# Convolution, state-space and two attention layers over 512 tokens

A Trainium2 kernel in Tile, and a series of changes to it. Each change is traced through the code, then its result is given.

The kernel streams weight blocks from HBM, splits each into a high and a low F32R part, and multiplies them on TensorE against activations that are split the same way. PSUM tiles come from `PM` and `PX`, wide SBUF tiles from `A` (tag "A"), and narrower ones from `F` (tags "Fe", "Fc" and "Fs"). A first stage runs a gated convolution, a chunked state-space scan over four chunks of 128 tokens, and a feed-forward block. Two layers of windowed attention with sinks and an MLP follow. Side work is written as generators that `tick` advances between matmuls. Data order comes from the scheduler's tracking of tile accesses, and `first` chains the first writes of each tag.

## The kernel

This version passes the check below. Parts that the changes do not touch are left out, as marked.

~~~python
from contextlib import ExitStack
import numpy as np
import concourse.bass as bass
import concourse.tile as tile
from concourse import mybir
from concourse._compat import with_exitstack
F32 = mybir.dt.float32
F32R = mybir.dt.float32r
BF16 = mybir.dt.bfloat16
I32 = mybir.dt.int32
AF = mybir.ActivationFunctionType
ALU = mybir.AluOpType
AX = mybir.AxisListType
PSUM = bass.MemoryType.PSUM
ALPHA = float(2.0 ** 0.25)
SHUF = list(range(8, 16)) + list(range(0, 8)) + list(range(16, 32))
VEC = [
    ("ln_in_g", 0, 8), ("ln_in_b", 0, 8), ("conv_dw_w", 0, 248), ("conv_dw_b", 0, 8),
    ("conv_ln_g", 0, 8), ("conv_ln_b", 0, 8), ("ssm_conv_w", 0, 96), ("ssm_conv_b", 0, 24),
    ("ssm_norm_w", 0, 16), ("ssm_d", 0, 16), ("ssm_dt_bias", 0, 1), ("ssm_a_log", 0, 1),
    ("ln1_g", 0, 8), ("ln1_b", 0, 8), ("ffn_dw_w", 0, 132), ("ffn_dw_b", 0, 44),
    ("ln2_g", 0, 8), ("ln2_b", 0, 8),
# ... lines 23 to 27 left out
VOFF = {}
NV = 0
# ... lines 30 to 32 left out
C_ID, C_ONE = 0, 128
C_COS, C_SIN = 256, 256 + 528
NC32 = 256 + 2 * 528
B_ID, B_SSD, B_ATT, B_SEL = 0, 128, 256, 512
# ... lines 37 to 39 left out
SEGX = [(16, 256, 128, 2), (272, 256, 128, 2)]
CH = 16
NBLK = 8 * 72 + 64 + 128 + 64 + 8 * 44 + 22 * 12 + 2 * (8 * 18 + 64 + 8 * 32 + 32 * 8 + 16 * 4)
NCHUNK = (NBLK + CH - 1) // CH
class Weights:
    def __init__(self, g, src, order):
        self.g, self.src, self.order = g, src, order
        self.raw, self.units, self.held = {}, {}, set()
        self.loaded = self.done = 0
    def hold(self, skip, n):
        u = (len(self.order) + 7) // 8 + skip
        assert u >= self.done, (u, self.done)
        self.held |= set(range(u, u + n))
    def load(self, parts):
        g, c = self.g, self.loaded
        self.loaded += 1
        r = self.raw[c] = g.wraw.tile([128, 2, 8, 128], F32, tag="raw", name="raw")
        src = self.src[c].rearrange("p (u k m) -> p u k m", u=2, k=8)
        n = 2 // parts
        for i in range(0, 2, n):
            g.dma(g.nc.sync, r[:, i:i + n], src[:, i:i + n])
            yield
    def _ahead(self, unit):
# ... lines 63 to 66 left out
        while self.done < min(2 * self.loaded, unit + (HAH if self.done in self.held else AHEAD)):
# ... lines 68 to 71 left out
            else:
                hi = g.whi.tile([128, 8, 128], F32R, tag="whi", name="whi")
                lo = g.wlo.tile([128, 8, 128], F32R, tag="wlo", name="wlo")
# ... lines 75 to 92 left out
def block_kernel(ctx, tc, xin, meta, wst, wdt, vec, c32, c16, out, order):
# ... lines 94 to 96 left out
    pool = lambda n, b, **k: ctx.enter_context(tc.tile_pool(name=n, bufs=b, **k))
# ... lines 98 to 103 left out
    def A(name, dt=F32R):
        return new(pa, [128, 2, 528], dt, "A", name)
    def F(name, dt=F32):
        tag = FTAG.get(name, "Fe")
        return new(pfs[tag], [128, 528], dt, tag, name)
    turn = {"side": True, "pm": 0, "px": 0}
    def PM(name="pm"):
        turn["pm"] += 1
        z = not turn["side"] and turn["pm"] % 3 == 0
        return new(pz if z else pm, [128, 512], F32, "pz" if z else "pm", name)
    def PX(name="px"):
        turn["px"] += 1
        z = turn["side"] and turn["px"] % 2 == 0
        return new(pz if z else px, [128, 512], F32, "pz" if z else "px", name)
    def S(shape, name, dt=F32):
        return sm.tile(shape, dt, tag=name, name=name)
    DEP = mybir.DependencyInfo(mybir.DependencyClass.NoSync, mybir.DependencyReason.DATA)
    tags, taken, last_in = {}, set(), {}
    def new(pool_, shape, dt, tag, name):
        t = pool_.tile(shape, dt, tag=tag, name=name)
        tags[t.tensor.name] = tag
        return t
    def first(r, o):
        n = o.tensor.name
        if n in tags and n not in taken:
            taken.add(n)
            tag = tags[n]
            if tag in last_in:
                tc.add_manual_dep(r.ins, last_in[tag], DEP, reason="slot order")
            last_in[tag] = r.ins.name
        return r
    def tt(o, a, b, op):
        return first(nc.vector.tensor_tensor(o, a, b, op=op), o)
    def stt(o, a, c, b, op0, op1):
        return first(nc.vector.scalar_tensor_tensor(o, a, c, b, op0=op0, op1=op1), o)
    def ts(o, a, c, d, **k):
        return first(nc.vector.tensor_scalar(o, a, c, d, **k), o)
    def act(o, a, f, **k):
        return first(nc.scalar.activation(o, a, f, **k), o)
    def acopy(o, a):
        return first(nc.scalar.copy(o, a), o)
    def mmul(o, a, b, start, stop):
        r = first(nc.tensor.matmul(o, a, b, start=start, stop=stop), o)
        return r
    def transpose(o, a, i):
        return first(nc.tensor.transpose(o, a, i), o)
    def dma(q, o, a):
        return first(q.dma_start(o, a), o)
    def memset(o, v):
        return first(nc.vector.memset(o, v), o)
# ... lines 154 to 156 left out
    def start(gen, every=0):
        t = [gen, every, every / 2]
        if every:
            tasks.append(t)
        else:
            finish(t)
        return t
    def finish(t):
        for _ in t[0]:
            pass
        if t in tasks:
            tasks.remove(t)
    def tick():
        for t in list(tasks):
            t[2] += 1
            while t[2] >= t[1]:
                t[2] -= t[1]
                if next(t[0], tasks) is tasks:
                    tasks.remove(t)
                    break
    cc = const.tile([128, C_COS], F32, tag="cc", name="cc")
    cb16 = const.tile([128, NC16], BF16, tag="cb16", name="cb16")
    vv = const.tile([128, NV], F32, tag="vv", name="vv")
# ... lines 180 to 197 left out
    def V(name, i=0, l=0):
        o = VOFF[name, l] + i
        return vv[:, o:o + 1]
    mhalf = const.tile([128, 4], F32, tag="mhalf", name="mhalf")
    nc.vector.memset(mhalf, -0.5)
    def rsqrt(v, p, n):
        y = S([128, 4], "rs_y")[:p, :n]
        nc.gpsimd.tensor_tensor(y, v, mhalf[:p, :n], op=ALU.pow)
        return y
    def colsum(acc, tk, nt):
        ps = PX("pcs")
        with tc.high_priority(offset=-LATE):
            for j in range(nt):
                mmul(ps[:tk, j:j + 1], acc[:, j * tk:(j + 1) * tk], ones[:, 0:1], start=True,
                     stop=True)
        return ps[:tk, :nt]
    def meansq(acc, tk, nt, width, eps):
        ps = colsum(acc, tk, nt)
        v = S([128, 4], "msv")[:tk, :nt]
        if isinstance(eps, float):
            ts(v, ps, 1.0 / width, eps, op0=ALU.mult, op1=ALU.add)
        else:
            stt(v, ps, 1.0 / width, eps, op0=ALU.mult, op1=ALU.add)
        return v
    def rstd_bcast(acc, tk, nt, width, eps):
        v = meansq(acc, tk, nt, width, eps)
        r = rsqrt(v, tk, nt)
        ps = PX("pbc")
        with tc.high_priority(offset=-LATE2):
            for j in range(nt):
                mmul(ps[:, j * tk:(j + 1) * tk], r[:, j:j + 1].to_broadcast([tk, 128]),
                     ident[:tk, :tk], start=True, stop=True)
        return ps[:, 0:nt * tk]
    def split(dst, src):
        acopy(dst[0], src)
        tt(dst[1], src, dst[0].bitcast(F32), op=ALU.subtract)
    def gemm(acts, name, segs, mt, kt0=0):
        pss = [PM() for _ in segs]
        n = len(acts)
        for k in range(n):
            hi, lo = ws.take((name, kt0 + k, mt))
            for p, (c0, cn) in zip(pss, segs):
                mmul(p[:, :cn], hi, acts[k][:, 0, c0:c0 + cn], start=(k == 0), stop=False)
                mmul(p[:, :cn], hi, acts[k][:, 1, c0:c0 + cn], start=False, stop=False)
            for p, (c0, cn) in zip(pss, segs):
                mmul(p[:, :cn], lo, acts[k][:, 0, c0:c0 + cn], start=False, stop=(k == n - 1))
            tick()
        return [p[:, :cn] for p, (c0, cn) in zip(pss, segs)]
    def gemm_ko(acts, name, ms):
        pss = [PM() for _ in ms]
        for k, x in enumerate(acts):
            for m, p in zip(ms, pss):
                hi, lo = ws.take((name, k, m))
                mmul(p, hi, x[:, 0, 0:512], start=(k == 0), stop=False)
                mmul(p, hi, x[:, 1, 0:512], start=False, stop=False)
                mmul(p, lo, x[:, 0, 0:512], start=False, stop=(k == len(acts) - 1))
        return pss
    def gemm_ab(acts, name, ms, segs, evac, then=None, kt0=0, first=None, again=False, bank=False,
                ko=False):
        n = len(acts)
        blk, pss = {}, {}
        def part(m, si, ks):
            c0, cn = segs[si][:2]
            if bank:
                if m not in pss:
                    pss[m] = PM()
                p = pss[m][:, si * cn:(si + 1) * cn]
            else:
                if (m, si) not in pss:
                    pss[m, si] = PM()
                p = pss[m, si][:, :cn]
            for k in ks:
                if (m, k) not in blk or again:
                    blk[m, k] = ws.take((name, kt0 + k, m))
                hi, lo = blk[m, k]
                mmul(p, hi, acts[k][:, 0, c0:c0 + cn], start=(k == 0), stop=False)
                mmul(p, hi, acts[k][:, 1, c0:c0 + cn], start=False, stop=False)
                mmul(p, lo, acts[k][:, 0, c0:c0 + cn], start=False, stop=(k == n - 1))
                tick()
            if ks[-1] == n - 1:
                evac(m, si, pss[m] if bank else p)
        k0 = {}
        if first is not None:
            for m in ms[:first[0]]:
                part(m, 0, range(first[1]))
                k0[m] = first[1]
            first[2]()
        for si in range(2):
            if ko:
                for k in range(n):
                    for m in ms:
                        part(m, si, [k])
            else:
                for m in ms:
                    part(m, si, range(0 if si else k0.get(m, 0), n))
            if si == 0 and then is not None:
                then()
    class Sum:
        def __init__(self, cn, late=0):
            self.late = late
            self.t, self.cn, self.n, self.prev = F("sum")[:, :cn], cn, 0, None
        def square(self, x):
            self.flush()
            if self.n == 0:
                act(self.t, x, AF.Square)
            else:
                self.prev = F("sq")[:, :self.cn]
                act(self.prev, x, AF.Square)
            self.n += 1
        def flush(self):
            if self.prev is not None:
                with tc.high_priority(offset=-self.late):
                    tt(self.t, self.t, self.prev, op=ALU.add)
                self.prev = None
            return self.t
    ALL = [(0, 512)]
    def layer_norm(tiles, seg, cb, acc=None):
        c0, cn, tk, nt = seg
        sl = slice(c0, c0 + cn)
# ... lines 317 to 332 left out
        for i in range(8):
# ... lines 334 to 336 left out
            yield
    def run(gen):
        for _ in gen:
            pass
# ... lines 341 to 384 left out
    def conv31(i):
        v = vts[i]
        if i % 2 == 0:
            cts["t"] = A(f"c{i}", F32)
        c = cts[i] = cts["t"][:, i % 2, 0:512]
        act(c, v, AF.Identity, scale=V("conv_dw_w", i * 31 + 30), bias=V("conv_dw_b", i))
        with tc.high_priority(offset=-CONV):
            for j in range(29, -1, -1):
                s = 30 - j
                stt(c[:, s:], v[:, :512 - s], V("conv_dw_w", i * 31 + j), c[:, s:],
                    op0=ALU.mult, op1=ALU.add)
    def glu(i):
        if i == 0:
            pa_, pg_ = gemm_ko(hA, "w_in", (0, 8))
        else:
            pa_, = gemm(hA, "w_in", ALL, i)
            pg_, = gemm(hA, "w_in", ALL, 8 + i)
        if i % 2 == 0:
            vts["t"] = A(f"v{i}", F32)
        v = vts["t"][:, i % 2, 0:512]
        act(v, pg_, AF.Tanh, scale=0.5)
        stt(v, v, 1.0, pa_, op0=ALU.add, op1=ALU.mult)
        vts[i] = v
        conv31(i)
    DT = {}
    def time_steps():
        raw = A("wdt", F32)[:, 0, 0:256]
        dma(nc.scalar, raw, wdt)
        ps = PM("pdt")[:, 0:128]
        for k in range(8):
            sl = slice(k * 32, (k + 1) * 32)
            for j in range(2):
                for c in range(4):
                    mmul(ps[32 * c:32 * c + 32], raw[:, sl],
                         hA[k][:, j, c * 128:(c + 1) * 128].bitcast(F32),
                         start=(k == 0 and j == 0), stop=(k == 7 and j == 1))
        yield
        w = lambda name: F(name)[:, 0:128]
        x, e, u, s = w("dtx"), w("dte"), w("dtu"), w("dts")
        act(x, ps, AF.Identity, bias=V("ssm_dt_bias"))
        stt(e, x, -1.0, x, op0=ALU.mult, op1=ALU.max)
        act(e, e, AF.Exp, scale=-1.0)
        ts(u, e, 2.0, None, op0=ALU.add)
        nc.vector.reciprocal(u, u)
        tt(s, e, u, op=ALU.mult)
        tt(e, s, s, op=ALU.mult)
        ts(u, e, 1.0 / 17, 1.0 / 15, op0=ALU.mult, op1=ALU.add)
        for n in (13, 11, 9, 7, 5, 3, 1):
            tt(u, u, e, op=ALU.mult)
            ts(u, u, 1.0 / n, None, op0=ALU.add)
        tt(u, u, s, op=ALU.mult)
        ts(x, x, 0.0, None, op0=ALU.max)
        stt(x, u, 2.0, x, op0=ALU.mult, op1=ALU.add)
        ah = S([128, 1], "ahead")
        act(ah, V("ssm_a_log"), AF.Exp)
        ts(s, x, ah, -1.0, op0=ALU.mult, op1=ALU.mult)
        memset(e, 0.0)
        nc.vector.tensor_tensor_scan(u, s, e, 0.0, op0=ALU.add, op1=ALU.add)
        yield
        tok = const.tile([128, 4, 4, 32], F32, tag="tok", name="tok")
        dtT, acs, dtds, cd = (tok[:, i] for i in range(4))
        pt = PX("pdt2")
        transpose(pt[:, 0:128], x, ident)
        transpose(pt[:, 128:256], u, ident)
        pv = pt[:, 0:256].rearrange("p (i c h) -> p i c h", i=2, c=4)
        first(nc.vector.tensor_copy(dtT, pv[:, 0]), dtT)
        first(nc.vector.tensor_copy(acs, pv[:, 1]), acs)
        ahl = F("ahl", BF16)[:, 0:512]
        b16 = F("dtb", BF16)[:, 0:128]
        memset(ahl[96:128], 0.0)
        for p in range(3):
            for c in range(4):
                acopy(ahl[32 * p:32 * p + 32, c * 128:(c + 1) * 128], u[32 * c:32 * c + 32])
            if p < 2:
                acopy(b16, u)
                tt(u, u, b16, op=ALU.subtract)
        yield
        pl = PX("plast")
        mmul(pl[:, 0:128], ident[:, 127:128].to_broadcast([128, 128]), acs.rearrange("p c h -> p (c h)"), start=True, stop=True)
        plv = pl[:, 0:128].rearrange("p (c h) -> p c h", c=4)
        act(cd, plv, AF.Exp)
        tt(dtds, plv, acs, op=ALU.subtract)
        act(dtds, dtds, AF.Exp)
        tt(dtds, dtT, dtds, op=ALU.mult)
        DT["t"] = ahl, dtT, acs, dtds, cd
    XG, YN = {}, {}
    def xbc_tile(m, dst):
        ps, = gemm(hA, "w_in", ALL, 32 + m)
        act(dst, ps, AF.Identity, scale=V("ssm_conv_w", m * 4 + 3), bias=V("ssm_conv_b", m))
        for j in (2, 1, 0):
            s = 3 - j
            stt(dst[:, s:], ps[:, :512 - s], V("ssm_conv_w", m * 4 + j), dst[:, s:],
                op0=ALU.mult, op1=ALU.add)
        th = F("th")[:, 0:512]
        act(th, dst, AF.Tanh)
        stt(dst, th, 1.0, dst, op0=ALU.add, op1=ALU.mult)
    def ssd_in(gr):
        bc = A(f"bc{gr}", F32)
        xbc_tile(16 + gr, bc[:, 0, 0:512])
        xbc_tile(20 + gr, bc[:, 1, 0:512])
        xs = [A(f"x{gr}_{j}", F32) for j in range(2)]
        for j in range(4):
            xbc_tile(4 * gr + j, xs[j // 2][:, j % 2, 0:512])
        XG[gr] = (bc, xs)
    def ssd_core(gr):
        ahl, dtT, acs, dtds, cd = DT["t"]
        bc, xs_ = XG[gr]
        bT, cT = bc[:, 0, 0:512], bc[:, 1, 0:512]
        pcb = PX("pcb")
        for c in range(4):
            sl = slice(c * 128, (c + 1) * 128)
            mmul(pcb[:, sl], bT[:, sl], cT[:, sl], start=True, stop=True)
        cbs = F("cbs")[:, 0:512]
        v3 = lambda t: t.rearrange("p (c s) -> p c s", c=4)
        tt(v3(cbs), v3(pcb), mask_ssd, op=ALU.mult)
        pbt = PX("pbt")
        for c in range(3):
            transpose(pbt[:, c * 128:(c + 1) * 128], bT[:, c * 128:(c + 1) * 128], ident)
        btok = F("btok")[:, 0:384]
        acopy(btok, pbt[:, 0:384])
        pend = []
        def flush():
            while pend:
                pend.pop(0)()
        for hf in range(2):
            X = xs_[hf]
# ... lines 511 to 513 left out
            pr = A("pr", F32).rearrange("p a b -> p (a b)")[:, 0:768].rearrange("p (c f) -> p c f", c=3)
            v4 = lambda ap: ap.rearrange("p c (h q) -> p c h q", h=4)
            for cp in range(2):
                pt = PX("ptx")
                for c in range(2):
                    for t in range(2):
                        cs = (2 * cp + c) * 128
                        transpose(pt[:, (2 * c + t) * 128:(2 * c + t + 1) * 128],
                                            X[:, t, cs:cs + 128], ident)
                pv = pt.rearrange("p (c h q) -> p c h q", c=2, h=4)
                bb = lambda a, n: a[:, 2 * cp:2 * cp + n, h0:h0 + 4, None].to_broadcast([128, n, 4, 64])
                tt(v4(xt[:, 2 * cp:2 * cp + 2]), pv, bb(dtT, 2), op=ALU.mult)
                n = 2 if cp == 0 else 1
                tt(v4(xd[:, 2 * cp:2 * cp + n]), pv[:, 0:n], bb(dtds, n), op=ALU.mult)
            yield
            flush()
            for c in range(3):
                ps = PX("pst")[:, 0:256]
                mmul(ps, btok[:, c * 128:(c + 1) * 128], xd[:, c, :], start=True, stop=True)
                if c == 0:
                    acopy(pr[:, 0, :], ps)
                else:
                    pq = pr[:, c, :].rearrange("p (h q) -> p h q", h=4)
                    tt(pq, pr[:, c - 1, :].rearrange("p (h q) -> p h q", h=4),
                       cd[:, c, h0:h0 + 4, None].to_broadcast([128, 4, 64]), op=ALU.mult)
                    tt(pr[:, c, :], pr[:, c, :], ps, op=ALU.add)
            yield
            for t in range(2):
                h = h0 + 2 * t
                pE = PX("pE")[:, 0:384]
                for r in range(2):
                    mmul(pE[64 * r:64 * r + 64], sel[:, h + r:h + r + 1].to_broadcast([128, 64]),
                         ahl[:, 128:512], start=True, stop=True)
                e = F("e")[:, 0:384]
                act(e, pE, AF.Exp)
                po = PX("po")[:, 0:384]
                for c in range(3):
                    mmul(po[:, c * 128:(c + 1) * 128], pr[:, c, 128 * t:128 * t + 128],
                         cT[:, (c + 1) * 128:(c + 2) * 128], start=True, stop=True)
                tt(e, e, po, op=ALU.mult)
                x_ = X[:, t, 0:512]
                d = V("ssm_d", 4 * gr + 2 * hf + t)
                stt(x_[:, 128:512], x_[:, 128:512], d, e, op0=ALU.mult, op1=ALU.add)
                act(x_[:, 0:128], x_[:, 0:128], AF.Copy, scale=d)
                decs = []
                for r in range(2):
                    pA = PX("pA")
                    mmul(pA, sel[:, h + r:h + r + 1].to_broadcast([128, 128]), ahl, start=True,
                         stop=True)
                    dec = F("dec")[:, 0:512]
                    for c in range(4):
                        sl = slice(c * 128, (c + 1) * 128)
                        act(dec[:, sl], pA[:, sl], AF.Relu, scale=-1.0, bias=acs[:, c, h + r:h + r + 1])
                    act(dec, dec, AF.Exp, scale=-1.0)
                    if r == 0:
                        flush()
                    tt(dec, dec, cbs, op=ALU.mult)
                    decs.append(dec)
                    if r == 0:
                        yield
                def products(t=t, decs=decs, xt=xt, x_=x_):
                    py = PX("py")
                    for c in range(4):
                        sl = slice(c * 128, (c + 1) * 128)
                        for r in range(2):
                            hc = 64 * (2 * t + r)
                            mmul(py[64 * r:64 * r + 64, sl], xt[:, c, hc:hc + 64], decs[r][:, sl],
                                 start=True, stop=True)
                    tt(x_, x_, py, op=ALU.add)
                pend.append(products)
                yield
        flush()
    def ssd_gate(gr):
        _, xs_ = XG.pop(gr)
        acc = F("zacc")[:, 0:512]
        for j in range(4):
            ps, = gemm(hA, "w_in", ALL, 16 + 4 * gr + j)
            y = xs_[j // 2][:, j % 2, 0:512]
            th = F("zth")[:, 0:512]
# ... lines 593 to 611 left out
    CN = {}
# ... lines 613 to 647 left out
    def conv_out(m):
        ps, = gemm([CN[k] for k in range(8)], "w_conv_out", ALL, m)
        t = gate.pop((0, m))
        stt(t, t, 1.0, ps, op0=ALU.add, op1=ALU.mult)
        tt(t, t, part[m], op=ALU.add)
        x = A(f"mix{m}")
        act(x[:, 0, 0:512], t, AF.Copy, scale=0.5)
        stt(x[:, 1, 0:512], t, 0.5, x[:, 0, 0:512].bitcast(F32), op0=ALU.mult, op1=ALU.subtract)
        mix.append(x)
# ... lines 657 to 678 left out
    ssd_in(3)
    t = start(ssd_core(3), EV['core3'])
    for m in range(2, 8):
        gate_tile(0, m)
# ... lines 683 to 687 left out
    finish(n)
    turn["side"] = False
    t = start(conv_norm(), EV['cn'])
    for m in range(8):
        if m < 6:
            gate_tile(1, m + 2)
        ssm_out(1, m)
    finish(t)
    ws.hold(8, 6)
    for m in range(8):
        conv_out(m)
    RS = {}
    def residual(m, si, ps):
        if m % 2 == 0 and si == 0:
            RS["t"] = A(f"r{m}", F32)
        if si == 0:
            RS[m] = RS["t"][:, m % 2, :]
        c0, cn = SEG512[si][:2]
        r = RS[m][:, 16 + c0:16 + c0 + cn]
        s = hA[m].bitcast(F32)
        stt(r, s[:, 0, c0:c0 + cn], ALPHA, ps, op0=ALU.mult, op1=ALU.add)
        stt(r, s[:, 1, c0:c0 + cn], ALPHA, r, op0=ALU.mult, op1=ALU.add)
        if m == 0:
            RS["acc", si] = F("racc")[:, 0:256]
        elif m == 1:
            tt(RS["acc", si], RS[0][:, 16 + c0:16 + c0 + cn], r, op=ALU.add)
        else:
            tt(RS["acc", si], RS["acc", si], r, op=ALU.add)
    def x_seg(si):
        c0, cn, tk, nt = SEG512[si]
        return 16 + c0, cn, tk, nt
    def ln1(si):
        c0, cn, _, _ = SEG512[si]
        def cb(i):
            x = RS[i][:, 16 + c0:16 + c0 + cn]
            hi, lo = hA[i][:, 0, c0:c0 + cn], hA[i][:, 1, c0:c0 + cn]
            act(hi, x, AF.Identity, scale=V("ln1_g", i), bias=V("ln1_b", i))
            ts(x, x, V("ln1_g", i), V("ln1_b", i), op0=ALU.mult, op1=ALU.add)
            tt(lo, x, hi.bitcast(F32), op=ALU.subtract)
        yield from layer_norm([RS[i] for i in range(8)], x_seg(si), cb, RS["acc", si])
# ... lines 728 to 731 left out
    def conv3(dst, ps, m):
        act(dst, ps, AF.Identity, scale=V("ffn_dw_w", m * 3 + 2), bias=V("ffn_dw_b", m))
        for j in (1, 0):
            s = 2 - j
            stt(dst[:, s:], ps[:, :512 - s], V("ffn_dw_w", m * 3 + j), dst[:, s:],
                op0=ALU.mult, op1=ALU.add)
# ... lines 738 to 760 left out
    def pre_tile(i, nxt, sl, sq):
        gain, l, dst = nxt["gain"], nxt["layer"], nxt["acts"]
        x, hi, lo = h[i][:, sl], dst[i][:, 0, sl], dst[i][:, 1, sl]
        act(hi, x, AF.Copy, scale=V(gain, i, l))
        stt(lo, x, V(gain, i, l), hi.bitcast(F32), op0=ALU.mult, op1=ALU.subtract)
        sq.square(x)
    def pre_scale(sq, si, seg, nxt):
        c0, cn, tk, nt = seg
        sq.flush()
        yield
        if nxt["square"]:
            v = meansq(sq.t, tk, nt, 1024, 1e-6)
            nxt["eps", si] = S([128, 4], "eps")[:tk, :nt]
            stt(nxt["eps", si], v, 1e-6, v, op0=ALU.mult, op1=ALU.mult)
        else:
            acopy(nxt["rb"][:, c0:c0 + cn], rstd_bcast(sq.t, tk, nt, 1024, 1e-6))
    def ln2(si):
# ... lines 778 to 781 left out
        def cb(i):
            act(h[i][:, c0:c0 + cn], h[i][:, c0:c0 + cn], AF.Identity, scale=V("ln2_g", i),
                bias=V("ln2_b", i))
            if si == 0:
                dma(nc.sync, h[i][:, 0:16], meta[:, i * 16:(i + 1) * 16])
            pre_tile(i, pre, sl, sq)
        yield from layer_norm(h, (c0, cn, tk, nt), cb, RS["acc", si])
        scales.append(start(pre_scale(sq, si, seg, pre), EV['ps']))
    def post_pre(fs, sums, segs, si, gain, l, nxt, eps):
        c0, cn, tk, nt = segs[si]
        sl = slice(c0, c0 + cn)
        sums[si].flush()
        r = rstd_bcast(sums[si].t, tk, nt, 1024, eps(si))
        sq = Sum(cn, SUML)
        for i in range(8):
            f = fs[i][:, sl]
            stt(f, f, V(gain, i, l), r, op0=ALU.mult, op1=ALU.mult)
            tt(h[i][:, sl], h[i][:, sl], f, op=ALU.add)
            if nxt is None:
                dma(nc.sync if i % 2 else nc.scalar, out[i, :, c0 - 16:c0 - 16 + cn], h[i][:, sl])
            else:
                pre_tile(i, nxt, sl, sq)
            yield
        if nxt is not None:
            scales.append(start(pre_scale(sq, si, segs[si], nxt), EV['ps']))
    def normed(ys, gain, l, seg, dst):
        c0, cn, tk, nt = seg
        sl = slice(c0, c0 + cn)
        sq = Sum(cn)
        for i in range(4):
            sq.square(ys[i][:, sl])
        sq.flush()
        r = rstd_bcast(sq.t, tk, nt, 512, 1e-6)
        for i in range(4):
            y = ys[i][:, sl]
            stt(y, y, V(gain, i, l), r, op0=ALU.mult, op1=ALU.mult)
            split((dst[i][:, 0, sl], dst[i][:, 1, sl]), y)
            if i % 2:
                yield
    def attention(l, Q, K, vt, vm, yP, norm, norms):
        def unit(b, pr):
            if b == 0:
                q0, nq, k0, nk, j0 = 0, 16, 0, 16, 128
            elif b == 1:
                q0, nq, k0, nk, j0 = 16, 128, 0, 144, 112
            else:
                q0, nq, k0, nk, j0 = 16 + 128 * (b - 1), 128, 16 + 128 * (b - 2), 256, 0
            sc = [PX("psc")[:nq, 0:2 * nk].rearrange("p (i k) -> p i k", i=2) for _ in range(2)]
            for i in range(2):
                for j, (a, kk) in enumerate(((0, 0), (1, 0), (0, 1))):
                    for r in range(2):
                        ro = slice(64 * r, 64 * r + 64)
                        mmul(sc[r][:, i, :], Q[2 * pr + i][ro, a, q0:q0 + nq],
                             K[ro, kk, k0:k0 + nk], start=(j == 0), stop=False)
                for r in range(2):
                    mmul(sc[r][:, i, :], identb[:, :nq], mask_att[:, j0:j0 + nk], start=False,
                         stop=True)
            ex = []
            for r in range(2):
                ps = sc[r]
                so = VOFF["sinks", l] + 4 * pr + 2 * r
                sk = vv[:nq, so:so + 2]
                st = S([128, 6, 2], "att")
                m, nm, es, sm_, den = (st[:nq, j, :] for j in range(5))
                nc.vector.tensor_reduce(m, ps, axis=AX.X, op=ALU.max)
                stt(m, m, 0.125, sk, op0=ALU.mult, op1=ALU.max)
                ts(nm, m, -1.0, None, op0=ALU.mult)
                tt(es, sk, m, op=ALU.subtract)
                p = F("p")[:nq, 0:2 * nk].rearrange("p (i k) -> p i k", i=2)
                for i in range(2):
                    act(p[:, i, :], ps[:, i, :], AF.Exp, scale=0.125, bias=nm[:, i:i + 1],
                        accum_out=sm_[:, i:i + 1])
                act(es, es, AF.Exp)
                ex.append((p, es, sm_, den))
            yield
            if b < 2:
                kbs = [(0, 16, vm)] + ([(16, 128, vt[:, 0, :])] if b else [])
# ... lines 859 to 861 left out
            for p, es, sm_, den in ex:
                tt(den, sm_, es, op=ALU.add)
                nc.vector.reciprocal(den, den)
                for i in range(2):
                    ts(p[:, i, :], p[:, i, :], den[:, i:i + 1], None, op0=ALU.mult)
                pt = PX("ppt")
                pT = F("pT")[:, 0:512]
                for j, (o, n, _) in enumerate(kbs):
# ... lines 870 to 873 left out
                if b < 2:
                    for j, (o, n, _) in enumerate(kbs):
                        acopy(v3(pT, j, n), v3(pt, j, n))
                else:
                    acopy(pT, pt)
                pTs.append(pT)
            yield
            po = PX("po")
            for i in range(2):
                for j, (o, n, v) in enumerate(kbs):
                    for r in range(2):
                        mmul(po[64 * r:64 * r + 64, 128 * i:128 * i + nq], v[:n, 64 * r:64 * r + 64],
                             pTs[r][:n, (2 * j + i) * 128:(2 * j + i) * 128 + nq],
                             start=(j == 0), stop=(j == len(kbs) - 1))
            acopy(yP[pr][:, :, q0:q0 + nq],
                  po[:, 0:256].rearrange("p (i q) -> p i q", i=2)[:, :, :nq])
        units = [(b, pr) for b in range(0 if l == 0 else 1, 5) for pr in range(2)]
        live = []
        for n in range(len(units) + LAG + LAG2):
            if n < len(units):
                live.append(unit(*units[n]))
                next(live[n])
            if LAG <= n < len(units) + LAG:
                next(live[n - LAG])
            if n >= LAG + LAG2:
                run(live[n - LAG - LAG2])
                if units[n - LAG - LAG2] == (2, 1):
                    norms.append(start(norm(0), EV['an']))
            yield
        norms.append(start(norm(1)))
    def operand(gain, layer, square, acts):
        return {"gain": gain, "layer": layer, "square": square, "acts": acts[:8],
                "rb": None if square else F("rb")}
    h, scales = [], []
    pre = operand("mix_pre_g", 0, False, ff)
    for m in range(4):
        ps, = gemm(ff, "w_ffn_down", [(16, 512)], m)
        for si in range(2):
            residual(m, si, ps[:, 256 * si:256 * si + 256])
    def begin_ln2():
        h.extend(RS[i] for i in range(8))
        pend.append(start(ln2(0), EV['ln2']))
    ws.hold(22, WI)
    gemm_ab(ff, "w_ffn_down", range(4, 8), SEGX, residual, begin_ln2, again=True)
    pend.append(start(ln2(1)))
    S528 = [(0, 264), (264, 264)]
    for l in range(2):
# ... lines 921 to 929 left out
        def qkv_tile(m):
            if m // 2 not in qkv_pair:
                qkv_pair[m // 2] = A("qkv", F32)
            return qkv_pair[m // 2][:, m % 2, :]
        def proj(dst, p, c0, cn):
            tt(dst[:, c0:c0 + cn], p, rb[:, c0:c0 + cn], op=ALU.mult)
        def rope(x, sl):
            sw = F("rsw")
            first(nc.vector.stream_shuffle(sw[:, sl], x[:, sl], SHUF), sw)
            tt(x[:, sl], x[:, sl], cos[:, sl], op=ALU.mult)
            tt(sw[:, sl], sw[:, sl], sin[:, sl], op=ALU.mult)
            tt(x[:, sl], x[:, sl], sw[:, sl], op=ALU.add)
        KV = {}
        def qkv_done(m):
            x = qkv.pop(m)
            if m == 4:
                rope(x, slice(0, 528))
                K = KV["k"] = A("k")
                split((K[:, 0, :], K[:, 1, :]), x)
            elif m == 5:
                vt = F("vt")[:, 0:512].rearrange("p (b d) -> p b d", b=4)
                vm = const.tile([16, 128], F32, tag="vm", name="vm")
# ... lines 952 to 966 left out
        def qkv_evac(m, si, ps):
            wait.append((m, si, ps))
            if m == 4:
                return
# ... lines 971 to 1020 left out
        def out_evac(m, si, ps):
            c0, cn = gsegs[si]
            acopy(o[m][:, c0:c0 + cn], ps)
            sums[si].square(ps)
# ... lines 1025 to 1037 left out
        for half in range(2):
# ... lines 1039 to 1057 left out
            def down_evac(m, si, ps, sg=gsegs):
                c0, cn = sg[si]
                fm = f[m][:, c0:c0 + cn]
                if half == 0:
                    acopy(fm, ps)
                else:
                    tt(fm, fm, ps, op=ALU.add)
                    fsums[si].square(fm)
            while scales:
                finish(scales.pop(0))
            if half == 1:
                fsums = [Sum(psegs[si][1]) for si in range(2)]
            sg = gsegs if half else one
            for m in range(4 if half else 8):
                for si, p in enumerate(gemm(ra, w_down, sg, m, kt0=16 * half)):
                    down_evac(m, si, p, sg)
        pre = operand("mix_pre_g", 1, False, ra) if l == 0 else None
        if l == 0:
            ws.hold(16, WI)
        post = lambda si: pend.append(start(post_pre(f, fsums, psegs, si, "mlp_post_g", l, pre,
                                                     lambda si: mlp["eps", si]),
                                            EV['post2'] * (1 - si)))
        gemm_ab(ra, w_down, range(4, 8), gsegs, down_evac, lambda: post(0), kt0=16, again=True)
        post(1)
    while pend:
        finish(pend.pop(0))
    assert len(order) == NBLK, (len(order), NBLK)
WI, UP, WO, FO, FU = 5, 4, 6, 6, 6
KO, KF, KI = 1, 0, 0
PRIO, P0, STP, CONV = 300, 10, 1000, 3000
SUML, LATE, LATE2 = 10, 40, 60
AHEAD, HAH, LAG, LAG2 = 1, 3, 1, 1
DTI = 1
EV = {"dt": 16, "core0": 6, "core1": 3, "core2": 7, "core3": 6, "cn": 4.5, "sn": 10, "att": 9,
      "ln1": 3, "ps": 4, "an": 4, "ln2": 0, "post": 5, "post2": 1.5}
NA, NW = 33, 2
NF = {"Fe": 4, "Fc": 4, "Fs": 6}
FTAG = {n: "Fc" for n in ("sum", "sq", "diag", "racc", "lnacc", "rb", "cw")}
FTAG.update({n: "Fs" for n in ("cbs", "btok", "e", "dec", "p", "pT", "vt", "ahl", "dtb")})
def _constants():
    import ml_dtypes
    c = np.zeros((128, NC32), np.float32)
    c[:, C_ID:C_ID + 128] = np.eye(128)
    c[:, C_ONE:C_ONE + 128] = 1.0
    pos = np.arange(528, dtype=np.float32)
    inv = np.power(np.float32(500000.0), -np.arange(0, 16, 2, dtype=np.float32) / np.float32(16))
    ang = (pos[:, None] * inv[None, :]).astype(np.float32)
    cos, sin = np.cos(ang).T, np.sin(ang).T
    c[:, C_COS:C_COS + 528] = 1.0
    for r in (0, 64):
        c[r:r + 8, C_COS:C_COS + 528] = cos
        c[r + 8:r + 16, C_COS:C_COS + 528] = cos
        c[r:r + 8, C_SIN:C_SIN + 528] = -sin
        c[r + 8:r + 16, C_SIN:C_SIN + 528] = sin
    b = np.zeros((128, NC16), np.float32)
    b[:, B_ID:B_ID + 128] = np.eye(128)
    s = np.arange(128)
    m = np.where(s[:, None] <= s[None, :], 1.0, 0.0)
    b[:, B_SSD:B_SSD + 128] = m
    for p in range(96):
        b[p, B_SEL + p % 32] = 1.0
    j = np.arange(256)
    m = np.where((j[None, :] <= s[:, None] + 128) & (j[None, :] > s[:, None]), 0.0, -1e30)
    b[:, B_ATT:B_ATT + 256] = m
    return c, b.astype(ml_dtypes.bfloat16)
_PERM = np.concatenate([np.r_[64 * i:64 * i + 64, 64 * (4 + i):64 * (4 + i) + 64] for i in range(4)])
def _vectors(inp):
    v = np.zeros((128, NV), np.float32)
    def put(name, l, a):
        v[:, VOFF[name, l]:VOFF[name, l] + a.shape[1]] = a
    cols = lambda a: a.reshape(-1, 128).T
    taps = lambda a: a.reshape(a.shape[0], -1, 128).transpose(2, 1, 0).reshape(128, -1)
    for n in ("ln_in_g", "ln_in_b"):
        put(n, 0, cols(inp[n]))
    for n in ("conv_dw_b", "conv_ln_g", "conv_ln_b", "ssm_conv_b", "ssm_norm_w", "ln1_g", "ln1_b",
              "ffn_dw_b", "ln2_g", "ln2_b"):
        put(n, 0, cols(inp[n][0]))
    for n in ("conv_dw_w", "ssm_conv_w", "ffn_dw_w"):
        put(n, 0, taps(inp[n][0]))
    put("ssm_d", 0, cols(np.repeat(inp["ssm_d"][0], 64)))
    for n in ("ssm_dt_bias", "ssm_a_log"):
        put(n, 0, np.tile(inp[n][0], 4)[:, None])
    for l in range(2):
        for n in ("mix_pre_g", "conv_out_g", "mix_post_g", "mlp_pre_g", "mlp_post_g"):
            put(n, l, cols(inp[n + "_2"][l]))
        put("attn_out_g", l, cols(inp["attn_out_g_2"][l][_PERM]))
        put("conv_w", l, taps(inp["conv_w_2"][l]))
        sk = inp["sinks_2"][l]
        put("sinks", l, np.broadcast_to(sk.reshape(2, 2, 2).transpose(1, 0, 2).reshape(1, 8), (128, 8)))
    return v
def _stream(inp, order):
    mats = {"w_conv_out": inp["w_conv_out"][0], "w_ssm_out": inp["w_ssm_out"][0],
            "w_o": inp["w_o"][0], "w_ffn_up": inp["w_ffn_up"][0], "w_ffn_down": inp["w_ffn_down"][0]}
    w = inp["w_in"][0]
    mats["w_in"] = np.concatenate([w[:, :7168], w[:, 7200:]], axis=1)
    for l in range(2):
        w = inp["w_in_2"][l]
        mats[f"w_in_2_{l}"] = np.concatenate([w[:, _PERM], w[:, 512:]], axis=1)
        w = inp["w_out_2"][l]
        mats[f"w_out_2_{l}"] = np.concatenate([w[_PERM], w[512:]], axis=0)
        mats[f"w_up_2_{l}"] = inp["w_up_2"][l]
        mats[f"w_down_2_{l}"] = inp["w_down_2"][l]
    st = np.zeros((NCHUNK, 128, CH, 128), np.float32)
    for n, (name, k, m) in enumerate(order):
        st[n // CH, :, n % CH, :] = mats[name][k * 128:(k + 1) * 128, m * 128:(m + 1) * 128]
    return st.reshape(NCHUNK, 128, CH * 128)
def _build():
    import concourse.bacc as _bacc
    nc = _bacc.Bacc("TRN2", target_bir_lowering=False, num_devices=1)
    shapes = [("xin", (512, 1024), F32), ("meta", (128, 128), F32), ("wst", (NCHUNK, 128, CH * 128), F32),
              ("wdt", (128, 256), F32), ("vec", (128, NV), F32), ("c32", (128, NC32), F32),
              ("c16", (128, NC16), BF16)]
    args = [nc.dram_tensor(n, s, d, kind="ExternalInput").ap() for n, s, d in shapes]
    args.append(nc.dram_tensor("out", (8, 128, 512), F32, kind="ExternalOutput").ap())
    order = []
    with tile.TileContext(nc) as tc:
        block_kernel(tc, *args, order)
    return nc, order
def kernel(**inputs):
    from concourse.bass_utils import run_bass_kernel_spmd as _run
    inp = {k: np.asarray(v) for k, v in inputs.items()}
    nc, order = _build()
    c32, c16 = _constants()
    wd = inp["w_in"][0][:, 7168:7200].reshape(8, 128, 32).transpose(1, 0, 2)
    arrays = {
        "xin": np.ascontiguousarray(inp["x"][0]),
        "meta": np.ascontiguousarray(inp["meta_tokens_2"].T.reshape(8, 128, 16).transpose(1, 0, 2).reshape(128, 128)),
        "wst": _stream(inp, order),
        "wdt": np.ascontiguousarray(wd.reshape(128, 256)),
        "vec": _vectors(inp), "c32": c32, "c16": c16,
    }
    r = _run(nc, [arrays], core_ids=[0])
    o = r.results[0]["out"]
    return np.ascontiguousarray(o.transpose(2, 0, 1).reshape(1, 512, 1024))
~~~

## The check

Each version is built for the chip and then run in the instruction-level simulator with its race detector on. The run must end, and the outputs must be finite and agree with the reference within bounds. A version can fail by a data race (a PSUM bank conflict among them), a semaphore race, a deadlock, NaN or inf, wrong values, a read of memory that it has not written, or a refusal by the build. The simulator fills memory that was never written with NaN and refuses most reads of bytes that still belong to an earlier tile. Tile gives a tile its slot at its first write; tiles of one tag take their slots in the order in which the code first writes them, while other ready work may be reordered; a deadlock over slots is found when the kernel is built.

## Change 1, to the kernel above

~~~diff
--- before.py
+++ after.py
@@ -408,20 +408,22 @@
         conv31(i)
     DT = {}
     def time_steps():
-        raw = A("wdt", F32)[:, 0, 0:256]
+        raw = A("wdt", F32).rearrange("p a b -> p (a b)")[:, 0:1024]
         dma(nc.scalar, raw, wdt)
-        ps = PM("pdt")[:, 0:128]
+        wh, wl = (A(f"wdt{j}").rearrange("p a b -> p (a b)")[:, 0:1024] for j in range(2))
+        split((wh, wl), raw)
+        ps = PM("pdt")
         for k in range(8):
-            sl = slice(k * 32, (k + 1) * 32)
-            for j in range(2):
-                for c in range(4):
-                    mmul(ps[32 * c:32 * c + 32], raw[:, sl],
-                         hA[k][:, j, c * 128:(c + 1) * 128].bitcast(F32),
-                         start=(k == 0 and j == 0), stop=(k == 7 and j == 1))
+            sl = slice(k * 128, (k + 1) * 128)
+            mmul(ps, wh[:, sl], hA[k][:, 0, 0:512], start=(k == 0), stop=False)
+            mmul(ps, wh[:, sl], hA[k][:, 1, 0:512], start=False, stop=False)
+            mmul(ps, wl[:, sl], hA[k][:, 0, 0:512], start=False, stop=(k == 7))
         yield
         w = lambda name: F(name)[:, 0:128]
         x, e, u, s = w("dtx"), w("dte"), w("dtu"), w("dts")
-        act(x, ps, AF.Identity, bias=V("ssm_dt_bias"))
+        for c in range(4):
+            q = slice(32 * c, 32 * c + 32)
+            act(x[q], ps[q, c * 128:(c + 1) * 128], AF.Identity, bias=V("ssm_dt_bias")[q])
         stt(e, x, -1.0, x, op0=ALU.mult, op1=ALU.max)
         act(e, e, AF.Exp, scale=-1.0)
         ts(u, e, 2.0, None, op0=ALU.add)
@@ -442,13 +444,13 @@
         nc.vector.tensor_tensor_scan(u, s, e, 0.0, op0=ALU.add, op1=ALU.add)
         yield
         tok = const.tile([128, 4, 4, 32], F32, tag="tok", name="tok")
-        dtT, acs, dtds, cd = (tok[:, i] for i in range(4))
+        dtT, nacs, dtds, cd = (tok[:, i] for i in range(4))
         pt = PX("pdt2")
         transpose(pt[:, 0:128], x, ident)
         transpose(pt[:, 128:256], u, ident)
         pv = pt[:, 0:256].rearrange("p (i c h) -> p i c h", i=2, c=4)
         first(nc.vector.tensor_copy(dtT, pv[:, 0]), dtT)
-        first(nc.vector.tensor_copy(acs, pv[:, 1]), acs)
+        ts(nacs, pv[:, 1], -1.0, None, op0=ALU.mult)
         ahl = F("ahl", BF16)[:, 0:512]
         b16 = F("dtb", BF16)[:, 0:128]
         memset(ahl[96:128], 0.0)
@@ -460,13 +462,13 @@
                 tt(u, u, b16, op=ALU.subtract)
         yield
         pl = PX("plast")
-        mmul(pl[:, 0:128], ident[:, 127:128].to_broadcast([128, 128]), acs.rearrange("p c h -> p (c h)"), start=True, stop=True)
+        mmul(pl[:, 0:128], ident[:, 127:128].to_broadcast([128, 128]), nacs.rearrange("p c h -> p (c h)"), start=True, stop=True)
         plv = pl[:, 0:128].rearrange("p (c h) -> p c h", c=4)
-        act(cd, plv, AF.Exp)
-        tt(dtds, plv, acs, op=ALU.subtract)
+        act(cd, plv, AF.Exp, scale=-1.0)
+        tt(dtds, nacs, plv, op=ALU.subtract)
         act(dtds, dtds, AF.Exp)
         tt(dtds, dtT, dtds, op=ALU.mult)
-        DT["t"] = ahl, dtT, acs, dtds, cd
+        DT["t"] = ahl, dtT, nacs, dtds, cd
     XG, YN = {}, {}
     def xbc_tile(m, dst):
         ps, = gemm(hA, "w_in", ALL, 32 + m)
@@ -487,7 +489,7 @@
             xbc_tile(4 * gr + j, xs[j // 2][:, j % 2, 0:512])
         XG[gr] = (bc, xs)
     def ssd_core(gr):
-        ahl, dtT, acs, dtds, cd = DT["t"]
+        ahl, dtT, nacs, dtds, cd = DT["t"]
         bc, xs_ = XG[gr]
         bT, cT = bc[:, 0, 0:512], bc[:, 1, 0:512]
         pcb = PX("pcb")
@@ -495,8 +497,7 @@
             sl = slice(c * 128, (c + 1) * 128)
             mmul(pcb[:, sl], bT[:, sl], cT[:, sl], start=True, stop=True)
         cbs = F("cbs")[:, 0:512]
-        v3 = lambda t: t.rearrange("p (c s) -> p c s", c=4)
-        tt(v3(cbs), v3(pcb), mask_ssd, op=ALU.mult)
+        acopy(cbs, pcb)
         pbt = PX("pbt")
         for c in range(3):
             transpose(pbt[:, c * 128:(c + 1) * 128], bT[:, c * 128:(c + 1) * 128], ident)
@@ -559,12 +560,12 @@
                 for r in range(2):
                     pA = PX("pA")
                     mmul(pA, sel[:, h + r:h + r + 1].to_broadcast([128, 128]), ahl, start=True,
-                         stop=True)
+                         stop=False)
+                    mmul(pA, identb, mask_ssd, start=False, stop=True)
                     dec = F("dec")[:, 0:512]
                     for c in range(4):
                         sl = slice(c * 128, (c + 1) * 128)
-                        act(dec[:, sl], pA[:, sl], AF.Relu, scale=-1.0, bias=acs[:, c, h + r:h + r + 1])
-                    act(dec, dec, AF.Exp, scale=-1.0)
+                        act(dec[:, sl], pA[:, sl], AF.Exp, bias=nacs[:, c, h + r:h + r + 1])
                     if r == 0:
                         flush()
                     tt(dec, dec, cbs, op=ALU.mult)
@@ -1112,7 +1113,7 @@
     b = np.zeros((128, NC16), np.float32)
     b[:, B_ID:B_ID + 128] = np.eye(128)
     s = np.arange(128)
-    m = np.where(s[:, None] <= s[None, :], 1.0, 0.0)
+    m = np.where(s[:, None] <= s[None, :], 0.0, -1e30)
     b[:, B_SSD:B_SSD + 128] = m
     for p in range(96):
         b[p, B_SEL + p % 32] = 1.0
@@ -1165,7 +1166,7 @@
     import concourse.bacc as _bacc
     nc = _bacc.Bacc("TRN2", target_bir_lowering=False, num_devices=1)
     shapes = [("xin", (512, 1024), F32), ("meta", (128, 128), F32), ("wst", (NCHUNK, 128, CH * 128), F32),
-              ("wdt", (128, 256), F32), ("vec", (128, NV), F32), ("c32", (128, NC32), F32),
+              ("wdt", (128, 1024), F32), ("vec", (128, NV), F32), ("c32", (128, NC32), F32),
               ("c16", (128, NC16), BF16)]
     args = [nc.dram_tensor(n, s, d, kind="ExternalInput").ap() for n, s, d in shapes]
     args.append(nc.dram_tensor("out", (8, 128, 512), F32, kind="ExternalOutput").ap())
@@ -1183,7 +1184,7 @@
         "xin": np.ascontiguousarray(inp["x"][0]),
         "meta": np.ascontiguousarray(inp["meta_tokens_2"].T.reshape(8, 128, 16).transpose(1, 0, 2).reshape(128, 128)),
         "wst": _stream(inp, order),
-        "wdt": np.ascontiguousarray(wd.reshape(128, 256)),
+        "wdt": np.ascontiguousarray(np.tile(wd, (1, 1, 4)).reshape(128, 1024)),
         "vec": _vectors(inp), "c32": c32, "c16": c16,
     }
     r = _run(nc, [arrays], core_ids=[0])
~~~

The time-step projection now runs as split F32R products over weights tiled four times, `acs` becomes the negated `nacs`, and the SSD causal mask moves from `cbs` into `pA` as an accumulated additive term. Two things are to be checked: whether the added mask makes every non-causal entry of `dec` zero and leaves the others unchanged, and whether tag "A" has slots for `raw`, `wh` and `wl` together.

Row s, column l of `pA` is built by two matmuls. The first, with `start=True`, puts the running sum A_l of head `h + r` in every row, because `sel` adds the three BF16 pieces in `ahl`. The second, `mmul(pA, identb, mask_ssd, start=False, stop=True)`, adds table row s. The Trainium skill's page "PSUM — Partial Sum Buffer" says that a matmul without `first_mm` adds where the bits are set, and the first matmul set them. The table adds 0.0 where s <= l and a finite value near -1e30 elsewhere. With `nacs` as -A_s, Exp gives exp(A_l - A_s) on the causal side and 0 on the other, so the unmasked, finite `cbs` meets a zero.

An "A" tile has 2 * 528 = 1056 columns, so 1024 fit, and NA is 33. `raw` is last read by `split`, `wh` and `wl` by the 24 matmuls into `ps`. Those matmuls also wait on `hA`, written earlier, and on a PSUM slot for `ps`. Of the "A" tiles in the printed lines, `hA` holds eight, the `glu` and `conv31` pairs at most eight and one `ssd_in` group three; with `raw`, `wh` and `wl` that makes 22, so the three need no slot that a later tile must give back.

Verdict: it passes the check.

Result: the version passed the check.

## Change 2, on top of change 1

~~~diff
--- before.py
+++ after.py
@@ -527,7 +527,6 @@
                 n = 2 if cp == 0 else 1
                 tt(v4(xd[:, 2 * cp:2 * cp + n]), pv[:, 0:n], bb(dtds, n), op=ALU.mult)
             yield
-            flush()
             for c in range(3):
                 ps = PX("pst")[:, 0:256]
                 mmul(ps, btok[:, c * 128:(c + 1) * 128], xd[:, c, :], start=True, stop=True)
@@ -541,6 +540,7 @@
             yield
             for t in range(2):
                 h = h0 + 2 * t
+                flush()
                 pE = PX("pE")[:, 0:384]
                 for r in range(2):
                     mmul(pE[64 * r:64 * r + 64], sel[:, h + r:h + r + 1].to_broadcast([128, 64]),
@@ -566,8 +566,6 @@
                     for c in range(4):
                         sl = slice(c * 128, (c + 1) * 128)
                         act(dec[:, sl], pA[:, sl], AF.Exp, bias=nacs[:, c, h + r:h + r + 1])
-                    if r == 0:
-                        flush()
                     tt(dec, dec, cbs, op=ALU.mult)
                     decs.append(dec)
                     if r == 0:
@@ -833,24 +831,22 @@
                     for r in range(2):
                         ro = slice(64 * r, 64 * r + 64)
                         mmul(sc[r][:, i, :], Q[2 * pr + i][ro, a, q0:q0 + nq],
-                             K[ro, kk, k0:k0 + nk], start=(j == 0), stop=False)
-                for r in range(2):
-                    mmul(sc[r][:, i, :], identb[:, :nq], mask_att[:, j0:j0 + nk], start=False,
-                         stop=True)
+                             K[ro, kk, k0:k0 + nk], start=(j == 0), stop=(j == 2))
             ex = []
             for r in range(2):
-                ps = sc[r]
                 so = VOFF["sinks", l] + 4 * pr + 2 * r
                 sk = vv[:nq, so:so + 2]
                 st = S([128, 6, 2], "att")
                 m, nm, es, sm_, den = (st[:nq, j, :] for j in range(5))
-                nc.vector.tensor_reduce(m, ps, axis=AX.X, op=ALU.max)
-                stt(m, m, 0.125, sk, op0=ALU.mult, op1=ALU.max)
+                p = F("p")[:nq, 0:2 * nk].rearrange("p (i k) -> p i k", i=2)
+                for i in range(2):
+                    first(nc.vector.tensor_tensor_reduce(
+                        p[:, i, :], sc[r][:, i, :], mask_att[:nq, j0:j0 + nk], 0.125,
+                        sk[:, i:i + 1], op0=ALU.add, op1=ALU.max, accum_out=m[:, i:i + 1]), p)
                 ts(nm, m, -1.0, None, op0=ALU.mult)
                 tt(es, sk, m, op=ALU.subtract)
-                p = F("p")[:nq, 0:2 * nk].rearrange("p (i k) -> p i k", i=2)
                 for i in range(2):
-                    act(p[:, i, :], ps[:, i, :], AF.Exp, scale=0.125, bias=nm[:, i:i + 1],
+                    act(p[:, i, :], p[:, i, :], AF.Exp, bias=nm[:, i:i + 1],
                         accum_out=sm_[:, i:i + 1])
                 act(es, es, AF.Exp)
                 ex.append((p, es, sm_, den))
@@ -891,6 +887,8 @@
         units = [(b, pr) for b in range(0 if l == 0 else 1, 5) for pr in range(2)]
         live = []
         for n in range(len(units) + LAG + LAG2):
+            if n >= LAG + LAG2:
+                run(live[n - LAG - LAG2])
             if n < len(units):
                 live.append(unit(*units[n]))
                 next(live[n])
@@ -1113,7 +1111,7 @@
     b = np.zeros((128, NC16), np.float32)
     b[:, B_ID:B_ID + 128] = np.eye(128)
     s = np.arange(128)
-    m = np.where(s[:, None] <= s[None, :], 0.0, -1e30)
+    m = np.where(s[:, None] <= s[None, :], 1.0, 0.0)
     b[:, B_SSD:B_SSD + 128] = m
     for p in range(96):
         b[p, B_SEL + p % 32] = 1.0
~~~

The change moves `flush` in `ssd_core`, computes attention's masked scores and maximum with `tensor_tensor_reduce`, runs older units earlier, and writes ones and zeros into the B_SSD table. Two things are to be checked: whether `tensor_tensor_reduce` leaves scaled, masked scores in `p` and their maximum with the sink in `m`, and whether the B_SSD values suit the matmul that accumulates `mask_ssd` into `pA`.

For each i, `tensor_tensor_reduce` takes `sc[r][:, i, :]` from PSUM and `mask_att` from SBUF, adds them with `op0=ALU.add`, scales by 0.125 into `p[:, i, :]`, and reduces with `ALU.max` from `sk[:, i:i + 1]` into `m`. `nm` and `es` read `m` afterwards, and the Exp reads `p` with no second 0.125. Scores and maximum are what the mask matmul and `stt` gave, so this place holds.

`mmul(pA, identb, mask_ssd, start=False, stop=True)` still adds the table into `pA`. The table now adds 1.0 where s <= l and 0.0 elsewhere, so a non-causal entry keeps A_l, and the Exp with bias `nacs` writes exp(A_l - A_s). A is the running sum of `ts(s, x, ah, -1.0, op0=ALU.mult, op1=ALU.mult)`, which falls with every token, so for l < s the exponent is a positive sum of s - l steps. A step of softplus(0) = 0.69 at rate 1 already gives 88.0 over 127 steps. Heads with larger steps pass 88.7, where fp32 Exp is infinite, and nothing clamps `pA` before that read.

Verdict: it produces NaN or inf.

Result: the version produced NaN or inf.

~~~text
NonfiniteError: dt.float32@pA_1533_set:[[512, 128], [1, 128]]_acted has 1412 nonfinite elements, 8.6181640625%
~~~

## Change 3, on top of change 1

This one passes the check and is taken as given; a later change starts from it.

~~~diff
--- before.py
+++ after.py
@@ -527,7 +527,6 @@
                 n = 2 if cp == 0 else 1
                 tt(v4(xd[:, 2 * cp:2 * cp + n]), pv[:, 0:n], bb(dtds, n), op=ALU.mult)
             yield
-            flush()
             for c in range(3):
                 ps = PX("pst")[:, 0:256]
                 mmul(ps, btok[:, c * 128:(c + 1) * 128], xd[:, c, :], start=True, stop=True)
@@ -541,6 +540,7 @@
             yield
             for t in range(2):
                 h = h0 + 2 * t
+                flush()
                 pE = PX("pE")[:, 0:384]
                 for r in range(2):
                     mmul(pE[64 * r:64 * r + 64], sel[:, h + r:h + r + 1].to_broadcast([128, 64]),
@@ -566,8 +566,6 @@
                     for c in range(4):
                         sl = slice(c * 128, (c + 1) * 128)
                         act(dec[:, sl], pA[:, sl], AF.Exp, bias=nacs[:, c, h + r:h + r + 1])
-                    if r == 0:
-                        flush()
                     tt(dec, dec, cbs, op=ALU.mult)
                     decs.append(dec)
                     if r == 0:
@@ -697,10 +695,11 @@
     ws.hold(8, 6)
     for m in range(8):
         conv_out(m)
-    RS = {}
+    RS, hP = {}, []
     def residual(m, si, ps):
         if m % 2 == 0 and si == 0:
             RS["t"] = A(f"r{m}", F32)
+            hP.append(RS["t"])
         if si == 0:
             RS[m] = RS["t"][:, m % 2, :]
         c0, cn = SEG512[si][:2]
@@ -805,6 +804,32 @@
             yield
         if nxt is not None:
             scales.append(start(pre_scale(sq, si, segs[si], nxt), EV['ps']))
+    def last(fs, fP, sums, seg, gain, l, eps):
+        c0, cn, tk, nt = seg
+        sl = slice(c0, c0 + cn)
+        ps = PX("pcs")[:tk, :nt]
+        for j in range(nt):
+            for t in (sums.t, sums.prev):
+                mmul(ps[:, j:j + 1], t[:, j * tk:(j + 1) * tk], ones[:, 0:1], start=(t is sums.t),
+                     stop=(t is sums.prev))
+        v = S([128, 4], "msv")[:tk, :nt]
+        stt(v, ps, 1.0 / 1024, eps, op0=ALU.mult, op1=ALU.add)
+        r = rsqrt(v, tk, nt)
+        for i in range(8):
+            act(fs[i][:, sl], fs[i][:, sl], AF.Copy, scale=V(gain, i, l))
+        pb = PX("pbc")[:, 0:cn]
+        for j in range(nt):
+            mmul(pb[:, j * tk:(j + 1) * tk], r[:, j:j + 1].to_broadcast([tk, 128]), ident[:tk, :tk],
+                 start=True, stop=True)
+        for i in range(4):
+            f2, h2 = fP[i][:, :, sl], hP[i - 4][:, :, sl]
+            tt(f2, f2, pb[:, None, :].to_broadcast([128, 2, cn]), op=ALU.mult)
+            if i < 2:
+                first(nc.gpsimd.tensor_tensor(h2, h2, f2, op=ALU.add), h2)
+            else:
+                tt(h2, h2, f2, op=ALU.add)
+            dma(nc.sync if i % 2 else nc.scalar,
+                out[2 * i:2 * i + 2, :, c0 - 16:c0 - 16 + cn].rearrange("i p c -> p i c"), h2)
     def normed(ys, gain, l, seg, dst):
         c0, cn, tk, nt = seg
         sl = slice(c0, c0 + cn)
@@ -833,24 +858,22 @@
                     for r in range(2):
                         ro = slice(64 * r, 64 * r + 64)
                         mmul(sc[r][:, i, :], Q[2 * pr + i][ro, a, q0:q0 + nq],
-                             K[ro, kk, k0:k0 + nk], start=(j == 0), stop=False)
-                for r in range(2):
-                    mmul(sc[r][:, i, :], identb[:, :nq], mask_att[:, j0:j0 + nk], start=False,
-                         stop=True)
+                             K[ro, kk, k0:k0 + nk], start=(j == 0), stop=(j == 2))
             ex = []
             for r in range(2):
-                ps = sc[r]
                 so = VOFF["sinks", l] + 4 * pr + 2 * r
                 sk = vv[:nq, so:so + 2]
                 st = S([128, 6, 2], "att")
                 m, nm, es, sm_, den = (st[:nq, j, :] for j in range(5))
-                nc.vector.tensor_reduce(m, ps, axis=AX.X, op=ALU.max)
-                stt(m, m, 0.125, sk, op0=ALU.mult, op1=ALU.max)
+                p = F("p")[:nq, 0:2 * nk].rearrange("p (i k) -> p i k", i=2)
+                for i in range(2):
+                    first(nc.vector.tensor_tensor_reduce(
+                        p[:, i, :], sc[r][:, i, :], mask_att[:nq, j0:j0 + nk], 0.125,
+                        sk[:, i:i + 1], op0=ALU.add, op1=ALU.max, accum_out=m[:, i:i + 1]), p)
                 ts(nm, m, -1.0, None, op0=ALU.mult)
                 tt(es, sk, m, op=ALU.subtract)
-                p = F("p")[:nq, 0:2 * nk].rearrange("p (i k) -> p i k", i=2)
                 for i in range(2):
-                    act(p[:, i, :], ps[:, i, :], AF.Exp, scale=0.125, bias=nm[:, i:i + 1],
+                    act(p[:, i, :], p[:, i, :], AF.Exp, bias=nm[:, i:i + 1],
                         accum_out=sm_[:, i:i + 1])
                 act(es, es, AF.Exp)
                 ex.append((p, es, sm_, den))
@@ -891,15 +914,15 @@
         units = [(b, pr) for b in range(0 if l == 0 else 1, 5) for pr in range(2)]
         live = []
         for n in range(len(units) + LAG + LAG2):
+            if n >= LAG + LAG2:
+                run(live[n - LAG - LAG2])
             if n < len(units):
                 live.append(unit(*units[n]))
                 next(live[n])
             if LAG <= n < len(units) + LAG:
                 next(live[n - LAG])
-            if n >= LAG + LAG2:
-                run(live[n - LAG - LAG2])
-                if units[n - LAG - LAG2] == (2, 1):
-                    norms.append(start(norm(0), EV['an']))
+            if n >= LAG + LAG2 and units[n - LAG - LAG2] == (2, 1):
+                norms.append(start(norm(0), EV['an']))
             yield
         norms.append(start(norm(1)))
     def operand(gain, layer, square, acts):
@@ -1079,9 +1102,11 @@
                                                      lambda si: mlp["eps", si]),
                                             EV['post2'] * (1 - si)))
         gemm_ab(ra, w_down, range(4, 8), gsegs, down_evac, lambda: post(0), kt0=16, again=True)
-        post(1)
+        if l == 0:
+            post(1)
     while pend:
         finish(pend.pop(0))
+    last(f, fP, fsums[1], psegs[1], "mlp_post_g", 1, mlp["eps", 1])
     assert len(order) == NBLK, (len(order), NBLK)
 WI, UP, WO, FO, FU = 5, 4, 6, 6, 6
 KO, KF, KI = 1, 0, 0
~~~

## Change 4, to the kernel above

~~~diff
--- before.py
+++ after.py
@@ -410,6 +410,9 @@
     def time_steps():
         raw = A("wdt", F32)[:, 0, 0:256]
         dma(nc.scalar, raw, wdt)
+        w2 = A("wdt2")
+        wh, wl = (w2[:, j, 0:256] for j in range(2))
+        split((wh, wl), raw)
         ps = PM("pdt")[:, 0:128]
         for k in range(8):
             sl = slice(k * 32, (k + 1) * 32)
@@ -442,13 +445,13 @@
         nc.vector.tensor_tensor_scan(u, s, e, 0.0, op0=ALU.add, op1=ALU.add)
         yield
         tok = const.tile([128, 4, 4, 32], F32, tag="tok", name="tok")
-        dtT, acs, dtds, cd = (tok[:, i] for i in range(4))
+        dtT, nacs, dtds, cd = (tok[:, i] for i in range(4))
         pt = PX("pdt2")
         transpose(pt[:, 0:128], x, ident)
         transpose(pt[:, 128:256], u, ident)
         pv = pt[:, 0:256].rearrange("p (i c h) -> p i c h", i=2, c=4)
         first(nc.vector.tensor_copy(dtT, pv[:, 0]), dtT)
-        first(nc.vector.tensor_copy(acs, pv[:, 1]), acs)
+        ts(nacs, pv[:, 1], -1.0, None, op0=ALU.mult)
         ahl = F("ahl", BF16)[:, 0:512]
         b16 = F("dtb", BF16)[:, 0:128]
         memset(ahl[96:128], 0.0)
@@ -460,13 +463,13 @@
                 tt(u, u, b16, op=ALU.subtract)
         yield
         pl = PX("plast")
-        mmul(pl[:, 0:128], ident[:, 127:128].to_broadcast([128, 128]), acs.rearrange("p c h -> p (c h)"), start=True, stop=True)
+        mmul(pl[:, 0:128], ident[:, 127:128].to_broadcast([128, 128]), nacs.rearrange("p c h -> p (c h)"), start=True, stop=True)
         plv = pl[:, 0:128].rearrange("p (c h) -> p c h", c=4)
-        act(cd, plv, AF.Exp)
-        tt(dtds, plv, acs, op=ALU.subtract)
+        act(cd, plv, AF.Exp, scale=-1.0)
+        tt(dtds, nacs, plv, op=ALU.subtract)
         act(dtds, dtds, AF.Exp)
         tt(dtds, dtT, dtds, op=ALU.mult)
-        DT["t"] = ahl, dtT, acs, dtds, cd
+        DT["t"] = ahl, dtT, nacs, dtds, cd
     XG, YN = {}, {}
     def xbc_tile(m, dst):
         ps, = gemm(hA, "w_in", ALL, 32 + m)
@@ -487,7 +490,7 @@
             xbc_tile(4 * gr + j, xs[j // 2][:, j % 2, 0:512])
         XG[gr] = (bc, xs)
     def ssd_core(gr):
-        ahl, dtT, acs, dtds, cd = DT["t"]
+        ahl, dtT, nacs, dtds, cd = DT["t"]
         bc, xs_ = XG[gr]
         bT, cT = bc[:, 0, 0:512], bc[:, 1, 0:512]
         pcb = PX("pcb")
@@ -563,11 +566,10 @@
                     dec = F("dec")[:, 0:512]
                     for c in range(4):
                         sl = slice(c * 128, (c + 1) * 128)
-                        act(dec[:, sl], pA[:, sl], AF.Relu, scale=-1.0, bias=acs[:, c, h + r:h + r + 1])
-                    act(dec, dec, AF.Exp, scale=-1.0)
+                        act(dec[:, sl], pA[:, sl], AF.Exp, bias=nacs[:, c, h + r:h + r + 1])
                     if r == 0:
                         flush()
-                    tt(dec, dec, cbs, op=ALU.mult)
+                    stt(dec, dec, 1.0, cbs, op0=ALU.min, op1=ALU.mult)
                     decs.append(dec)
                     if r == 0:
                         yield
~~~

The change splits the time-step weights into a new tile `w2`, stores negated sums as `nacs`, and replaces the Relu and Exp pair with one Exp clamped at one during the product with `cbs`. Two things are to be checked: whether the clamped `dec` times `cbs` is finite and right on both sides of the diagonal, and whether `w2` gets and releases its "A" slot without upsetting slot order.

`cbs` is `pcb` times `mask_ssd`, so its entries with s > l are zero. Row s, column l of `pA` holds the running sum A_l, and `nacs` supplies -A_s, so the single `AF.Exp` writes exp(A_l - A_s) into `dec`. A sums `ts(s, x, ah, -1.0, op0=ALU.mult, op1=ALU.mult)` and falls with each token. For l < s the exponent is a positive sum of s - l steps, which the Relu used to hold at zero. A step of softplus(0) = 0.69 at rate 1 gives 88.0 over 127 steps; heads with larger steps pass 88.7, and fp32 Exp of `pA` is infinite there. `stt(dec, dec, 1.0, cbs, op0=ALU.min, op1=ALU.mult)` comes after that write, and the check fails the inf of this `AF.Exp` where it arises. By arithmetic alone the minimum would turn it into 1 and the zero in `cbs` would erase it, but the inf has already been written.

`w2` takes one "A" slot through `first` inside `acopy`. `split` is its only use, since the matmuls still read `raw`, so no later read holds the slot.

Verdict: it produces NaN or inf.

Result: the version produced NaN or inf.

~~~text
NonfiniteError: dt.float32@pA_1557_set:[[512, 128], [1, 128]]_acted has 1412 nonfinite elements, 8.6181640625%
~~~

## Change 5, on top of change 3

~~~diff
--- before.py
+++ after.py
@@ -858,22 +858,24 @@
                     for r in range(2):
                         ro = slice(64 * r, 64 * r + 64)
                         mmul(sc[r][:, i, :], Q[2 * pr + i][ro, a, q0:q0 + nq],
-                             K[ro, kk, k0:k0 + nk], start=(j == 0), stop=(j == 2))
+                             K[ro, kk, k0:k0 + nk], start=(j == 0), stop=False)
+                for r in range(2):
+                    mmul(sc[r][:, i, :], identb[:, :nq], mask_att[:, j0:j0 + nk], start=False,
+                         stop=True)
             ex = []
             for r in range(2):
+                ps = sc[r]
                 so = VOFF["sinks", l] + 4 * pr + 2 * r
                 sk = vv[:nq, so:so + 2]
                 st = S([128, 6, 2], "att")
                 m, nm, es, sm_, den = (st[:nq, j, :] for j in range(5))
+                nc.vector.tensor_reduce(m, ps, axis=AX.X, op=ALU.max)
+                stt(m, m, 0.125, sk, op0=ALU.mult, op1=ALU.max)
+                ts(nm, m, -1.0, None, op0=ALU.mult)
+                tt(es, sk, m, op=ALU.subtract)
                 p = F("p")[:nq, 0:2 * nk].rearrange("p (i k) -> p i k", i=2)
                 for i in range(2):
-                    first(nc.vector.tensor_tensor_reduce(
-                        p[:, i, :], sc[r][:, i, :], mask_att[:nq, j0:j0 + nk], 0.125,
-                        sk[:, i:i + 1], op0=ALU.add, op1=ALU.max, accum_out=m[:, i:i + 1]), p)
-                ts(nm, m, -1.0, None, op0=ALU.mult)
-                tt(es, sk, m, op=ALU.subtract)
-                for i in range(2):
-                    act(p[:, i, :], p[:, i, :], AF.Exp, bias=nm[:, i:i + 1],
+                    act(p[:, i, :], ps[:, i, :], AF.Exp, scale=0.125, bias=nm[:, i:i + 1],
                         accum_out=sm_[:, i:i + 1])
                 act(es, es, AF.Exp)
                 ex.append((p, es, sm_, den))
@@ -914,8 +916,6 @@
         units = [(b, pr) for b in range(0 if l == 0 else 1, 5) for pr in range(2)]
         live = []
         for n in range(len(units) + LAG + LAG2):
-            if n >= LAG + LAG2:
-                run(live[n - LAG - LAG2])
             if n < len(units):
                 live.append(unit(*units[n]))
                 next(live[n])
~~~

The change returns attention to a mask matmul into `sc` followed by `tensor_reduce` and a scaled Exp, and removes the `run` call at the top of the unit loop. Two things are to be checked: whether `sc` holds the complete masked scores before `tensor_reduce` and Exp read them, and whether every `unit` generator reaches its write of `yP` before `norm` reads it.

For each i, three products per r go into `sc[r][:, i, :]`, the first with `start=(j == 0)`. The matmul with `identb[:, :nq]` then adds the mask rows and closes the group before i = 1 starts. `tensor_reduce` and the Exp read the same tile afterwards, so they are ordered behind all four matmuls, and 0.125 is applied once to the maximum and once in the Exp. The scores hold.

A `unit` generator yields after `ex` is filled and again after `pTs` is filled. Only past the second yield does it compute `po` and run `acopy(yP[pr][:, :, q0:q0 + nq], ...)`. With LAG = 1, `next(live[n])` starts unit n at step n, and `next(live[n - LAG])` resumes it once, at the following step. The version it starts from resumed each unit a third time with `run(live[n - LAG - LAG2])`, and the loop now holds no such call. Each generator stays suspended, and its `yP` columns are never written. `norm(0)` and `norm(1)` are still started, and the Square in `normed` reads those `y` tiles: bytes that still belong to an earlier tile.

Verdict: it reads memory that it has not written, or goes out of bounds.

Result: the version read memory that it had not written, or went out of bounds.

~~~text
RuntimeError: Attempt to read data for sbuf tensor ya0_9112 (id: 924) accessed memory that's potentially conflicting with
  - wheld_8576 (line 123, id: 873)
~~~
